# A change to a kernel

A Trainium2 kernel in Tile. Each change is traced through the code before it is run; then its result is given, and at the end why.

## The inputs

From the reference program:

~~~python
D_MODEL = 1024
BATCH = 1
SEQ = 1024
DEPTH = 1
CHUNK = 64
PLE_DIM = 256
ROPE_THETA = 10000.0
NORM_EPS = 1e-6
GLA_HEADS = 4
GLA_WIDTH = D_MODEL // 2
GLA_DK = GLA_WIDTH // 2 // GLA_HEADS
GLA_DV = GLA_WIDTH // GLA_HEADS
GLA_GATE_RANK = 16
GLA_GATE_NORM = 16.0
DIFF_HEADS = 4
DIFF_WIDTH = D_MODEL - GLA_WIDTH
DIFF_DV = DIFF_WIDTH // DIFF_HEADS
DIFF_DQK = DIFF_DV // 2
Q_BLOCK = 128
D_FF = 256 * ((8 * D_MODEL // 3 + 255) // 256)
CONV_W = 3
IN_SIZES = (GLA_HEADS * GLA_DK, GLA_HEADS * GLA_DK, GLA_WIDTH, GLA_WIDTH, GLA_GATE_RANK,
            DIFF_WIDTH, DIFF_WIDTH, DIFF_WIDTH)
IN_COLS = sum(IN_SIZES)
kernel_name = "hymba_gla_diffattn_convffn_ple"
_first_inputs = setup_inputs
_narrow_inputs = setup_inputs
~~~

The reference program's inputs, by name, type and shape:

~~~text
x: float32 [1, 1024, 1024]
p: float32 [1, 1, 1024, 256]
positions: int32 [1, 1024]
norm_mix: float32 [1, 1024]
w_in: float32 [1, 1024, 3088]
w_a_up: float32 [1, 16, 256]
b_a: float32 [1, 256]
gla_norm: float32 [1, 512]
lam_q1: float32 [1, 64]
lam_k1: float32 [1, 64]
lam_q2: float32 [1, 64]
lam_k2: float32 [1, 64]
diff_norm: float32 [1, 512]
w_out: float32 [1, 1024, 1024]
norm_ffn: float32 [1, 1024]
w_up: float32 [1, 1024, 5632]
conv_w: float32 [1, 3, 5632]
conv_b: float32 [1, 5632]
w_down: float32 [1, 2816, 1024]
norm_ple: float32 [1, 1024]
w_ple_gate: float32 [1, 1024, 1024]
w_ple_proj: float32 [1, 256, 1024]
norm_final: float32 [1024]
~~~

## The kernel

This version passes the check below. Parts that the changes do not touch are left out, as marked.

~~~python
import heapq
from contextlib import ExitStack
import concourse.bass as bass
import concourse.tile as tile
from concourse import mybir
from concourse.masks import make_identity
from concourse._compat import with_exitstack
F32 = mybir.dt.float32
F32R = mybir.dt.float32r
I32 = mybir.dt.int32
BF16 = mybir.dt.bfloat16
AF = mybir.ActivationFunctionType
ALU = mybir.AluOpType
AX = mybir.AxisListType
PSUM = bass.MemoryType.PSUM
P = 128
# ... lines 17 to 23 stand in the diff
GLO = (0, 1)
M03 = 2
LATE = 1
EARLY = 5
PSC = 4
LASTQ = 6
WOD = 16.0
WOS = 2
SQA = 0
FILL_END = 4
ROWS = 6
PRI = [1, 2, 1, 4, 3, 2, 1, 1]
DEL = [1.5, 5.0, 4.0, 2.6]
LOW = ['wo2', 'pp', 'wpp']
T = 1024
D = 1024
KB = D // P
HALF = 512
# ... lines 42 to 44 left out
DFF = 2816
NJ = DFF // P
# ... lines 47 to 60 left out
class Line:
    def __init__(self):
        self.now, self.n = 0.0, 0
        self.free = {"A": 0.0, "V": 0.0, "G": 0.0}
        self.todo = {"A": [], "V": [], "G": []}
        self.done, self.held, self.alias = {}, {}, {}
    def op(self, eng, cols, fn, prio=2, after=(), delay=0.0, key=None):
        self.n += 1
        key = key or self.n
        o = [eng, 0.07 + cols * {"A": 0.00087, "V": 0.00104, "G": 0.0023}[eng], fn, prio, list(after), self.now + delay, key]
        self.place(o)
        return key
# ... lines 73 to 96 left out
    def mark(self, key, t):
        self.done[key] = t
        for o in self.held.pop(key, []):
            self.place(o)
    def step(self, cost):
        self.now += cost
        while self.next(self.now):
            pass
    def need(self, *keys):
        for key in keys:
            while key not in self.done:
                if not self.next(1e9):
                    raise ValueError(key)
            self.now = max(self.now, self.done[key] + 0.1)
@with_exitstack
def kernel_body(ctx: ExitStack, tc: tile.TileContext, a, out, dbg=None):
    nc = tc.nc
    act, dve, pool, pe, sp = nc.scalar, nc.vector, nc.gpsimd, nc.tensor, nc.sync
    def mm(o, l, r, start, stop):
        return pe.matmul(o, l, r, start=start, stop=stop)
    def mm3(o, lh, ll, rh, rl, start, stop):
        mm(o, lh, rh, start, False)
        mm(o, lh, rl, False, False)
        mm(o, ll, rh, False, stop)
    def split(raw, hi, lo, lo_eng=None):
        act.copy(hi, raw)
        (lo_eng or dve).tensor_sub(lo, raw, hi.bitcast(F32))
    cst = ctx.enter_context(tc.tile_pool(name="cst", bufs=1))
    dram = ctx.enter_context(tc.tile_pool(name="dram", bufs=1, space=bass.MemoryType.DRAM))
    wp = ctx.enter_context(tc.tile_pool(name="wp", bufs=2))
    xu = ctx.enter_context(tc.tile_pool(name="xu", bufs=16))
    sm = ctx.enter_context(tc.tile_pool(name="sm", bufs=3))
    def ctile(shape, dt=F32, name="c"):
        wcnt[0] += 1
        return wp.tile(shape, dt, name=f"{name}{wcnt[0]}", tag="c", bufs=2)
# ... lines 132 to 134 left out
    ones_d = ones_r.bitcast(F32)
# ... lines 136 to 151 left out
    def after(ins):
# ... lines 153 to 157 left out
    wcnt = [0]
    def xt(shape, dt=F32R):
        wcnt[0] += 1
        return xu.tile(shape, dt, name=f"xt{wcnt[0]}", tag="xu")
    def raw_tile(src, shape):
        t = wp.tile(shape, F32, name=f"raw{wcnt[0]}", tag="raw")
# ... lines 164 to 166 left out
    def load_w(src, shape, lo_eng=None, new=None):
        raw = raw_tile(src, shape)
        n = wcnt[0]
        if new is None:
            hi = wp.tile(shape, F32R, name=f"wh{n}", tag="w", bufs=8)
            lo = wp.tile(shape, F32R, name=f"wl{n}", tag="w", bufs=8)
        else:
            hi, lo = new(0), new(1)
# ... lines 175 to 180 left out
    pp_d = dram.tile([2, 4, P, 2, HALF], F32, name="pp_d")
# ... lines 182 to 184 left out
    with ExitStack() as ph:
        r1 = ph.enter_context(tc.tile_pool(name="r1", bufs=1, side="right"))
        pd = ph.enter_context(tc.tile_pool(name="pd", bufs=2, space=PSUM))
        pm = ph.enter_context(tc.tile_pool(name="pm", bufs=1, space=PSUM))
        pn = ph.enter_context(tc.tile_pool(name="pn", bufs=1, space=PSUM))
        rstd = cst.tile([P, T], F32, name="rstd")
# ... lines 191 to 213 left out
        with tc.tile_pool(name="st", bufs=1, side="right") as st:
# ... lines 215 to 228 left out
            for h in range(2):
                acc = st.tile([P, HALF], F32, name="acc", bufs=2)
                g_ps = [pb.tile([P, HALF], F32, name=f"gps{i}", tag="gv") for i in range(4)]
                for kp in range(4):
                    raw = st.tile([P, 2, HALF], F32, name="xraw", bufs=4)
                    if h == 0 and kp < FIRST:
                        wraw = wp.tile([P, 2, HALF], F32, name=f"wraw{kp}", tag="raw")
                        wcnt[0] += 1
                        hi, lo = (wp.tile([P, 2, HALF], F32R, name=f"{n}{wcnt[0]}", tag="w", bufs=8) for n in ("wh", "wl"))
# ... lines 238 to 261 left out
                    sq = st.tile([P, 2, HALF], F32, name="sq", bufs=2)
# ... lines 263 to 268 left out
                    if kp == 3:
                        ms = pm.tile([P, HALF], F32, name=f"ms{h}", tag="m")
# ... lines 271 to 327 left out
        with ExitStack() as gs:
# ... lines 329 to 365 left out
            S = [None, None]
# ... lines 367 to 409 left out
            def mix(h, hp, qf, qb, kf, kbt, kdT, dec):
# ... lines 411 to 415 left out
                    at = g.tile([P, 2, P], F32, name="at", bufs=2)
# ... lines 417 to 450 left out
                for e in range(2):
                    hd = 2 * hp + e
                    last = e == 1
                    sq = g.tile([P, HALF], F32, name="sb" if last else "gsq")
# ... lines 455 to 458 left out
                    ms = pm.tile([P, HALF], F32, name="gms", tag="m")
# ... lines 460 to 504 left out
        def yt(shape, dt=F32R):
            wcnt[0] += 1
            return yu.tile(shape, dt, name=f"yt{wcnt[0]}", tag="yu")
# ... lines 508 to 552 left out
    pd = ctx.enter_context(tc.tile_pool(name="pd2", bufs=2, space=PSUM, reuse_waits="tile"))
    pt = ctx.enter_context(tc.tile_pool(name="pt", bufs=1, space=PSUM, reuse_waits="tile"))
    hs, U = [[], []], {}
    def hblk(h, fb):
        return hs[h][fb // 2][:, fb % 2]
    sqs = {}
    def proj2(h, sq_tile):
        hs_ = slice(h * HALF, (h + 1) * HALF)
        for q in range(4):
            hs[h].append((xt if h else yt)([P, 2, HALF], F32))
            sp.dma_start(hs[h][q], h1_d[h, q])
        for fb in range(KB):
            q, b = divmod(fb, 2)
            fs = slice(fb * P, (fb + 1) * P)
            if fb > 1:
                line.need(("h", h, fb - 2))
            ps = pd.tile([P, HALF], F32, name="psw2", tag="d")
            for k in range(4):
                mm3(ps, wo2[k][0][:, fs], wo2[k][1][:, fs], od[k][0][:, hs_], od[k][1][:, hs_], k == 0, k == 3)
                line.step(0.68)
                if k < 3:
                    yield
            def add(fb=fb, q=q, b=b, ps=ps):
                dve.tensor_add(hblk(h, fb), hblk(h, fb), ps)
                if b:
                    sp.dma_start(h2_d[h, q], hs[h][q])
# ... lines 579 to 585 stand in the diff
                if not (h and q == 3):
                    k_ = line.op("G", HALF, lambda q=q: pool.tensor_add(sqs[h, q][:, 0], sqs[h, q][:, 0], sqs[h, q][:, 1]),
                                 1, (k_,), key=("sq", h, 0) if q == 0 else None)
                    if q:
                        line.op("G", HALF, lambda q=q: pool.tensor_add(sqs[h, q][:, 0], sqs[h, q][:, 0], sqs[h, q - 1][:, 0]),
                                1, (k_, ("sq", h, q - 1)), key=("sq", h, q))
            yield
    def rooted(key, ms, rs, new):
        tmp = []
        def sqr():
            tmp.append(new())
            act.activation(tmp[0], rs, AF.Square)
        k_ = None
        for e, fn in (
                ("A", lambda: act.activation(rs, ms, AF.Ln, bias=epsc)),
                ("A", lambda: act.activation(rs, rs, AF.Exp, scale=-0.5)),
                ("A", sqr),
                ("V", lambda: dve.scalar_tensor_tensor(out=tmp[0], in0=ms, scalar=EPS, in1=tmp[0],
                                                       op0=ALU.add, op1=ALU.mult)),
                ("V", lambda: dve.scalar_tensor_tensor(out=rs, in0=tmp[0], scalar=3.0, in1=rs,
# ... lines 606 to 611 stand in the diff
    sched.enter_context(tc.manual_schedule(engines={pe.engine, act.engine, dve.engine}))
    with ExitStack() as ph:
        ap_ = ph.enter_context(tc.tile_pool(name="at1", bufs=1, side="right", reuse_waits="tile"))
        aq = ph.enter_context(tc.tile_pool(name="at2", bufs=1, side="right", reuse_waits="tile"))
        pS = ph.enter_context(tc.tile_pool(name="pS", bufs=2, space=PSUM, reuse_waits="tile"))
        po = ph.enter_context(tc.tile_pool(name="po2", bufs=1, space=PSUM, reuse_waits="tile"))
        nrow = ap_.tile([1, 2, 64], BF16, name="nrow")
# ... lines 619 to 628 stand in the diff
                sp.dma_start(raw, src)
            else:
                raw = raw_tile(src, shape)
            two = [lambda t: t[:, 0:HALF], lambda t: t[:, HALF:T]] if len(shape) == 2 else [lambda t: t[:, 0], lambda t: t[:, 1]]
            hl = []
            def do(f):
                if not hl:
                    hl.extend((new(shape), new(shape)))
                    store(*hl)
                act.copy(f(hl[0]), f(raw))
            for i, f in enumerate(two):
                mid = line.op("A", HALF, lambda f=f: do(f), prio, (wait,) if wait else (), delay + 0.5 * i)
                le, lo_ = ("G", pool) if key[0] in LOW else ("V", dve)
                line.op(le, HALF, lambda f=f: lo_.tensor_sub(f(hl[1]), f(raw), f(hl[0]).bitcast(F32)), prio, (mid,),
                        key=key if i else None)
# ... lines 644 to 665 left out
        def score(w, hd, j, i, mp):
            qb = 2 * j + i
            W = (qb + 1) * P
            if mp == 0:
                w.append([sm.tile([P, 2], F32, name="ssum"), None])
# ... lines 671 to 695 left out
            k_ = line.op("V", W, lambda: dve.tensor_reduce(out=nb, in_=s[:, 0:W], op=ALU.max, axis=AX.X, negate=True), 2)
# ... lines 697 to 721 left out
            line.op("V", wid, lambda: dve.tensor_sub(tl[:, 0:wid], tp[:, 0:wid], th[:, 0:wid].bitcast(F32)), 0, (k_,),
                    key=("t", hd, j, kp))
# ... lines 724 to 740 left out
        def squares(hd, j, o):
            sq = ap_.tile([P, 256], F32, name="asq", tag="aon", bufs=4)
            osb = ap_.tile([P, 256], F32, name="osb", tag="aon", bufs=4)
            k_ = line.op("V", 256, lambda: dve.tensor_copy(osb, o), PRI[0], key=("o", hd, j))
# ... lines 745 to 747 left out
        def normed(hd, j, ms, osb, sq):
            line.need(("s", hd, j), ("o", hd, j))
            mm(ms, ones_d, sq, True, True)
            on = ap_.tile([P, 256], F32, name="aon", tag="aon", bufs=4)
            oc = slice(j * 256, (j + 1) * 256)
            oh, ol = od[hd]
            def scaled():
                dve.scalar_tensor_tensor(out=osb, in0=osb, scalar=dfs[:, hd:hd + 1], in1=sq,
                                         op0=ALU.mult, op1=ALU.mult)
                if dbg:
                    sp.dma_start(dbg["od"][hd, :, oc], osb)
            line.step(0.45)
            k_ = None
            for e, fn in (
                    ("A", lambda: act.activation(sq, ms, AF.Ln, bias=leps)),
                    ("A", lambda: act.activation(sq, sq, AF.Exp, scale=-0.5)),
                    ("V", lambda: dve.scalar_tensor_tensor(out=sq, in0=ms, scalar=mlim, in1=sq,
                                                           op0=ALU.is_lt, op1=ALU.mult)),
                    ("A", lambda: act.activation(on, sq, AF.Square)),
                    ("V", lambda: dve.scalar_tensor_tensor(out=on, in0=ms, scalar=leps, in1=on,
                                                           op0=ALU.add, op1=ALU.mult)),
                    ("V", lambda: dve.scalar_tensor_tensor(out=sq, in0=on, scalar=3.0, in1=sq,
                                                           op0=ALU.subtract, op1=ALU.mult)),
                    ("V", scaled)):
                k_ = line.op(e, 256, fn, 1, (k_,) if k_ else ())
            k_ = line.op("A", 256, lambda: act.copy(oh[:, oc], osb), PRI[4], (k_,))
            line.op("V", 256, lambda: dve.tensor_sub(ol[:, oc], osb, oh[:, oc].bitcast(F32)), 3, (k_,), key=("n", hd, j))
            issued.add((hd, j))
        def load_part(h):
            load_split(a["w_ple_proj"][h], [P, 2, HALF], yt, DEL[0], lambda hi, lo: wpp.update({h: (hi, lo)}),
                       ("wpp", h), PRI[2], yt)
            load_split(a["pT"][h], [P, 2, HALF], yt, DEL[1], lambda hi, lo: pp.update({h: (hi, lo)}), ("pp", h), PRI[2],
                       wait=("wpp", h))
        def beside():
            wo = {}
            for tbs in ((0,), (1,), (2,), (3,), (4,), (5,), (6, 7)):
                line.need(*[("e", tb - 2) for tb in tbs if tb > 1])
                ps = [pd.tile([P, HALF], F32, name="pst", tag="d") for tb in tbs]
                for kb in range(KB):
                    for t_, tb in zip(ps, tbs):
                        tm(t_, dvw, tb, (kb,))
                        line.step(0.64)
                        if (tb, kb % 2) == (7, 1):
                            line.mark(("dvw", kb // 2), line.now)
                            if kb == 3:
                                line.need(*[("e", tb) for tb in range(ROWS)])
                                load_v(1, 0, ROWS)
                        if tbs[0] == 6 and tb == 6 and kb % 2 == 0:
                            k = kb // 2
                            load_split(a["w_out"][k * P:(k + 1) * P, :], [P, D], wt, DEL[3],
                                       lambda hi, lo, k=k: wo.update({k: (hi, lo)}), ("wo", k), PRI[3], wait=("dvw", k))
                        if (kb, tb) != (KB - 1, tbs[-1]):
                            yield
                for t_, tb in zip(ps, tbs):
                    diff_v_end(tb, t_)
                yield
            line.need(*[("wo", k) for k in range(4)])
            for h in range(2):
                r = raw_tile(a["xT"][h, 0], [P, 2, HALF])
                for q in range(4):
                    for b in range(2):
                        fs = slice((2 * q + b) * P, (2 * q + b + 1) * P)
                        ps = pd.tile([P, HALF], F32, name="psw", tag="d")
                        for k in range(4):
                            mm3(ps, wo[k][0][:, fs], wo[k][1][:, fs], og[k][h][0], og[k][h][1], k == 0, k == 3)
                            line.step(0.64)
                            if k < 3:
                                yield
                        def add(h=h, q=q, b=b, ps=ps, r=r):
                            dve.tensor_add(r[:, b], r[:, b], ps)
                            if b:
                                sp.dma_start(h1_d[h, q], r)
                        line.op("V", 512, add, PRI[5], key=("w", h, q, b))
                        if b == 0 and q < 3:
                            if h and q == 0:
                                line.need(("pp", 0))
                            rn = raw_tile(a["xT"][h, q + 1], [P, 2, HALF])
                        yield
# ... lines 826 to 850 stand in the diff
            for _ in proj2(0, lambda q: aq.tile([P, 2, HALF], F32, name="sq3", tag=("p1024", "p1")[q % 2])):
                yield
        issued = set()
        more = beside()
        steps = [(hd, j) for hd in range(4) for j in range(4)]
        ws = [[] for _ in steps]
        def work(n, ahead):
            items = []
            if ahead < len(steps):
                hd, j = steps[ahead]
                for i in range(2):
                    for mp in range(2):
                        items.append(((2 * j + i + 1) * 0.107, lambda i=i, mp=mp: score(ws[ahead], hd, j, i, mp)))
# ... lines 864 to 870 left out
        def run(items):
            for _, f in items:
# ... lines 873 to 891 left out
        for n, (hd, j) in enumerate(steps):
# ... lines 893 to 901 left out
            if n == 12:
                for k in range(4):
                    load_split(a["w_out"][(4 + k) * P:(5 + k) * P, :], [P, D], wt, WOD + WOS * k,
                               lambda hi, lo, k=k: wo2.update({k: (hi, lo)}), ("wo2", k), 5, yt)
# ... lines 906 to 925 left out
        for _ in more:
            pass
        line.need(("sq", 0, 3))
    ph = ctx.enter_context(ExitStack())
    fp = ph.enter_context(tc.tile_pool(name="fp", bufs=1, side="right", reuse_waits="tile"))
    cwt = fp.tile([P, 2 * NJ, 4], F32, name="cwt")
    sp.dma_start(cwt, a["conv"])
    dve.tensor_scalar(out=gfin, in0=gfin, scalar1=-0.5, scalar2=None, op0=ALU.mult)
    pu = tc.alloc_tile_pool(name="pu", bufs=5, space=PSUM, reuse_waits="tile")
    NP = 2
    def stile(shape=(P, T), dt=F32):
        wcnt[0] += 1
        return fp.tile(list(shape), dt, name=f"s{wcnt[0]}", tag="s", bufs=4)
# ... lines 939 to 947 stand in the diff
        def hi():
            hl.extend((new([P, 2, HALF]), new([P, 2, HALF])))
            act.copy(hl[0], src())
        k_ = line.op("A", T, hi, prio, after)
        line.op("V", T, lambda: dve.tensor_sub(hl[1], src(), hl[0].bitcast(F32)), prio, (k_,), key=(name, q))
    def scaled(h, q):
        k_ = None
        for b in range(2):
            fb = 2 * q + b
            k_ = line.op("V", HALF, lambda fb=fb: dve.scalar_tensor_tensor(
                out=hblk(h, fb), in0=hblk(h, fb), scalar=gffn[:, fb:fb + 1], in1=rstd[:, h * HALF:(h + 1) * HALF],
                op0=ALU.mult, op1=ALU.mult), 1, (("r", h),) + ((k_,) if k_ else ()), key=("x", h, q) if b else None)
    def sums():
        b11, b21, b12, b22 = hs[0][0:2], hs[0][2:4], hs[1][0:2], hs[1][2:4]
        t1 = {}
        for q in range(2):
            scaled(1, q)
            def sub(q=q):
                t1[q] = xt([P, 2, HALF], F32)
                dve.tensor_sub(t1[q], b12[q], b11[q])
            line.op("V", T, sub, 1, (("x", 1, q),), key=("t1", q))
            operand("T1", q, lambda q=q: t1[q], xt, (("t1", q),))
        for q in range(2):
            scaled(1, 2 + q)
            operand("B22", q, lambda q=q: b22[q], xt, (("x", 1, 2 + q),), 2)
        for q in range(2):
            line.op("V", T, lambda q=q: dve.tensor_sub(b12[q], b22[q], b12[q]), 3, (("t1", q), ("x", 1, 2 + q)), key=("t3", q))
            operand("T3", q, lambda q=q: b12[q], xt, (("t3", q), ("T1", 0), ("T1", 1)), 3)
        for q in range(2):
            line.op("V", T, lambda q=q: dve.tensor_add(b11[q], b12[q], b11[q]), 4, (("t3", q), ("B11", q)), key=("t2", q))
            operand("T2", q, lambda q=q: b11[q], xt, (("t2", q), *[(n, i) for n in ("B22", "T3") for i in range(2)]), 4)
        for q in range(2):
            line.op("V", T, lambda q=q: dve.tensor_sub(b21[q], b21[q], b11[q]), 5, (("t2", q), ("B21", q)), key=("t4", q))
# ... lines 981 to 1026 stand in the diff
    def bank(key):
        if len(last_read) >= 5:
            line.need(last_read[-5])
        last_read.append(key)
        return pu.tile([P, HALF], F32, name="psu", tag="u")
    def product(n, name, ps, more=False):
        w, c, u = PRODUCTS[name]
        line.need(("w", w, n))
        wh, wl = W[n][w]
        for kb in range(4):
            line.need((u, kb // 2))
            uh, ul = U[u][kb // 2]
            for l, r, i in ((wh, uh, 0), (wh, ul, 1), (wl, uh, 2)):
                pe.matmul(ps, l[:, c + kb], r[:, kb % 2], start=(kb, i) == (0, 0) and not more, stop=(kb, i) == (3, 2),
                          skip_group_check=more)
            line.step(0.68)
        line.mark((name, n), line.now)
    S = {}
    def first_tile(n):
        S[n, 0] = stile()
    def evict1(n, x):
        def copy():
            first_tile(n)
            act.copy(S[n, 0][:, HALF:T], x)
        line.op("A", HALF, copy, 0, ((("cv", n - 2),) if n > 1 else ()) + ((("cg", n - 2),) if n > 1 else ()), key=("s1", n))
    def evict_c11(n, x):
        line.op("A", HALF, lambda: act.copy(S[n, 0][:, 0:HALF], x), 0, (("s1", n),), key=("C11", n))
    def add_to(n, i, lo, ps, key, after, src=None):
        def fn():
            if (n, i) not in S:
                S[n, i] = stile()
            o = S[n, i][:, lo:lo + HALF]
            j, l = src or (i, lo)
            dve.tensor_add(o, S[n, j][:, l:l + HALF], ps)
        line.op("V", HALF, fn, 0, after, key=key)
    def conv(n):
        c_ = {}
        def taps(i, name, after):
            blk = n + i * NJ
            def first():
                c_[i] = ctile([P, T])
                act.activation(c_[i], S[n, i], AF.Identity, scale=cwt[:, blk, 2:3], bias=cwt[:, blk, 3:4])
            k_ = line.op("A", T, first, 1, after + ((("mul", n - 1),) if n else ()))
            for d in (1, 2):
                k_ = line.op("V", T * 1.05, lambda d=d: dve.scalar_tensor_tensor(
                    out=c_[i][:, d:T], in0=S[n, i][:, 0:T - d], scalar=cwt[:, blk, 2 - d:3 - d], in1=c_[i][:, d:T],
                    op0=ALU.mult, op1=ALU.add), 2, (k_,), key=(name, n) if d == 2 else None)
        taps(1, "cv", (("C21", n), ("C22", n)))
        taps(0, "cg", (("C11", n), ("C12", n)))
        k_ = line.op("A", T, lambda: act.activation(c_[0], c_[0], AF.Gelu_apprx_tanh), 1, (("cg", n),))
        def mul():
# ... lines 1078 to 1094 stand in the diff
        def c22():
            o = S[n, 1][:, HALF:T]
# ... lines 1097 to 1102 stand in the diff
        add_to(n, 0, HALF, z, ("C12", n), (("C21", n),))
        conv(n)
    def pair(n, then=None):
        y = bank(("U2", n))
        product(n, "P6", y)
        if then:
            then(0)
        x = bank(("C11", n))
        product(n, "P1", x)
        evict1(n, x)
        add_to(n, 0, HALF, y, ("U2", n), (("s1", n),))
        w = bank(("C21", n))
        product(n, "P7", w)
        add_to(n, 1, HALF, w, ("U3", n), (("U2", n),), (0, HALF))
        z = bank(("C12", n))
        product(n, "P5", z)
        add_to(n, 1, HALF, z, ("C22", n), (("U3", n),))
        line.need(("s1", n))
        product(n, "P2", x, True)
        evict_c11(n, x)
        line.need(("U3", n))
        if then:
            then(1)
        product(n, "P4", w, True)
# ... lines 1127 to 1131 left out
    G = {}
    def load_j(j, new_g, new_w, raw_g, delay):
        rg = raw_g()
# ... lines 1135 to 1137 left out
        for key, raw, new in (("dw", rw, new_w), ("dg", rg, new_g)):
            hl = []
            G[key, j] = hl
            def hi(hl=hl, raw=raw, new=new):
                hl.extend((new([P, T], F32R), new([P, T], F32R)))
                act.copy(hl[0], raw)
            k_ = line.op("A", T, hi, 3, delay=delay)
            line.op("V", T, lambda hl=hl, raw=raw: dve.tensor_sub(hl[1], raw, hl[0].bitcast(F32)), 3, (k_,), key=(key, j))
    def down_mm(ps, j, h, fb, start, stop):
        line.need(("dg", j), ("dw", j))
        (gh, gl), (dh, dl) = G["dg", j], G["dw", j]
        hs_, fs = slice(h * HALF, (h + 1) * HALF), slice(fb * P, (fb + 1) * P)
        mm3(ps, dh[:, fs], dl[:, fs], gh[:, hs_], gl[:, hs_], start, stop)
        line.step(0.68)
    nb = [0]
    def down_add(h, fb, ps, key):
        line.op("V", HALF, lambda: dve.tensor_add(hblk(h, fb), hblk(h, fb), ps), 0, key=key)
    def down_group(js, first=False, then=None):
        jobs = [(h, fb) for h in range(2) for fb in range(KB)]
        if first:
            group, jobs = jobs[:5], jobs[5:]
            ps = {}
            for x in group:
                nb[0] += 1
                ps[x] = bank(("down", nb[0]))
            for j in js:
                for x in group:
                    down_mm(ps[x], j, *x, j == js[0], j == js[-1])
            for i, x in enumerate(group):
                down_add(*x, ps[x], ("down", nb[0] - 4 + i))
        for i, (h, fb) in enumerate(jobs):
            nb[0] += 1
            ps = bank(("down", nb[0]))
            for j in js:
                down_mm(ps, j, h, fb, j == js[0], j == js[-1])
# ... lines 1173 to 1183 stand in the diff
            line.step(0.86)
# ... lines 1185 to 1227 stand in the diff
            if i == 0 and n + 1 < NJ:
                raws_up(n + 1)
                prep_cd(n + 1, 3, delay=4.0)
                prep_a(n + 1, 3, delay=8.0)
# ... lines 1232 to 1241 stand in the diff
        js.append(list(range(j0, j0 + c)))
        j0 += c
# ... lines 1244 to 1259 stand in the diff
            sp.dma_start(hs[h][q], h2_d[h, q])
    sgen = lambda: stile()
    down_group(js[0], True, lambda: load_group(1, sgen, 8.0))
    down_group(js[1], then=lambda: load_group(2, sgen, 6.0))
    down_group(js[2], then=lambda: load_group(3, sgen, 8.0))
    down_group(js[3], then=lambda: (load_group(4, sgen, 6.0), load_group(5, sgen, 6.0)))
    line.step(1000)
    prev, gts = ([(*G["dg", j], *G["dw", j]) for j in js[i]] for i in (4, 5))
    pu.release()
    pg = ph.enter_context(tc.tile_pool(name="pg", bufs=5, space=PSUM, reuse_waits="tile"))
    tab3 = act.preload_act_table_set(LN_EXP)
    line = Line()
    raws = {}
    def fetch(fb):
        raws[fb] = raw_tile(a["w_gate"][fb], [P, KB, P])
    def gate_split(fb, delay=0.0):
        lo_eng = "G" if fb in GLO else "V"
        def do():
            if fb in (2, 3):
                hl = [dtile((P, KB, P), F32R) for _ in range(2)]
            elif fb in (4, 5):
                hl = [xt([P, KB, P]) for i in range(2)]
            else:
                wcnt[0] += 1
                hl = [wp.tile([P, KB, P], F32R, name=f"wg{wcnt[0]}_{i}", tag="w", bufs=8) for i in range(2)]
            wg[fb] = hl
            act.copy(hl[0], raws[fb])
        k_ = line.op("A", T, do, 3, delay=delay)
        line.op(lo_eng, T, lambda: (pool if lo_eng == "G" else dve).tensor_sub(wg[fb][1], raws[fb], wg[fb][0].bitcast(F32)),
                3, (k_,), key=("gw", fb))
    nd = [0]
    def down_block(h, fb, gs, then=None):
        hs_ = slice(h * HALF, (h + 1) * HALF)
        fs = slice(fb * P, (fb + 1) * P)
# ... lines 1294 to 1297 left out
        ps = pg.tile([P, HALF], F32, name="psg", tag="g") if early else pd.tile([P, HALF], F32, name="psf", tag="d")
# ... lines 1299 to 1301 left out
        k_ = line.op("V", HALF, lambda: dve.tensor_add(hblk(h, fb), hblk(h, fb), ps), 0, key=("d", nd[0]))
# ... lines 1303 to 1305 left out
    def last_down(h, fb):
        def then(k_):
            if fb % 2 == 0:
                vv[h].append(tuple((xt if h else yt)([P, 2, HALF]) for _ in range(2)))
            hi, lo = (x[:, fb % 2] for x in vv[h][-1])
            k1 = line.op("A", HALF, lambda: act.activation(hi, hblk(h, fb), AF.Copy, scale=gple[:, fb:fb + 1]), 1, (k_,))
            line.op("V", HALF, lambda: dve.scalar_tensor_tensor(
                out=lo, in0=hblk(h, fb), scalar=gple[:, fb:fb + 1], in1=hi.bitcast(F32), op0=ALU.mult,
                op1=ALU.subtract), 1, (k1,), key=("v", h, fb))
            if fb % 2:
                q = fb // 2
                st = norm.setdefault(h, {})
                def square():
                    st[q] = stile((P, 2, HALF))
                    act.activation(st[q], hs[h][q], AF.Square)
                k1 = line.op("A", T, square, 2, (k_,) + ((("sq", h, q - 1),) if q > 1 else ()))
                k1 = line.op("G", HALF, lambda: pool.tensor_add(st[q][:, 0], st[q][:, 0], st[q][:, 1]), 1, (k1,),
                             key=("sq", h, q) if q == 0 else None)
                if q:
                    line.op("G", HALF, lambda: pool.tensor_add(st[q][:, 0], st[q][:, 0], st[q - 1][:, 0]), 1,
                            (k1, ("sq", h, q - 1)), key=("sq", h, q))
        down_block(h, fb, gts, then)
    def mean(h):
        line.need(("sq", h, 3))
        st = norm[h]
        st["ms"] = pt.tile([P, HALF], F32, name="ms3", tag="t")
# ... lines 1332 to 1344 left out
        k_ = line.op("A", W, ln, 0)
        k_ = line.op("A", W, ex, 0, (k_,))
        k_ = line.op("A", W, sqr, 0, (k_,))
        k_ = line.op("V", W, lambda: dve.scalar_tensor_tensor(out=tmp[0], in0=ms, scalar=EPS, in1=tmp[0],
                                                              op0=ALU.add, op1=ALU.mult), 0, (k_,))
        line.op("V", W, lambda: dve.scalar_tensor_tensor(out=rs, in0=tmp[0], scalar=3.0, in1=rs,
                                                         op0=ALU.subtract, op1=ALU.mult), 0, (k_,), key=key)
    ng, free = [0], []
    def gate(h, c0, c1, fb, st):
        W = c1 - c0
# ... lines 1355 to 1370 left out
        W = c1 - c0
# ... lines 1372 to 1390 left out
        k_ = line.op("V", W, scale, 1, [("r", h, 0)] + free[-2:-1], key=gkey)
        k_ = line.op("A", W, tanh, 1, (k_, st["root"]))
        k_ = line.op("V", W, lambda: dve.scalar_tensor_tensor(out=sg[0], in0=sg[0], scalar=1.0, in1=pr,
                                                              op0=ALU.add, op1=ALU.mult), 1, (k_,))
        k_ = line.op("V", W, lambda: dve.scalar_tensor_tensor(out=o, in0=sg[0], scalar=0.5, in1=o,
                                                              op0=ALU.mult, op1=ALU.add), 1, (k_,))
        free.append(k_ if fb == 0 else ("a", h, c0, fb))
        k_ = line.op("V" if fb == KB - 1 else "A", W, square, 1, (k_,), key=("q", h, c0, fb))
        if fb and not (end and fb >= LASTQ):
            e = "V" if end or fb > 5 else "G"
            line.op(e, W, lambda: (dve if e == "V" else pool).tensor_add(st["acc"], st["acc"], sg[0]),
                    2, (k_, ("q", h, c0, fb - 1) if fb == 1 else ("a", h, c0, fb - 1)), key=("a", h, c0, fb))
        if end and fb >= LASTQ:
            st["last", fb] = sg
    def mean2(h, c0, c1, st):
        st["ms"] = pt.tile([P, HALF], F32, name="ms4", tag="t")[:, 0:c1 - c0]
# ... lines 1407 to 1417 left out
        W = c1 - c0
# ... lines 1419 to 1425 left out
        for fb in range(KB):
# ... lines 1427 to 1443 left out
    with tc.manual_schedule(engines={pool.engine}):
# ... lines 1445 to 1448 left out
        for fb in range(KB):
# ... lines 1450 to 1452 left out
        for fb in range(KB):
# ... lines 1454 to 1459 left out
        part = PARTS[0]
        st = {}
        ready = []
        for fb in range(KB):
# ... lines 1464 to 1482 left out
        for fb in range(4, KB):
            x = gate(*part, fb, st)
            added(*part, fb, st, *x)
        for part_n in PARTS[1:]:
# ... lines 1487 to 1494 left out
            part, st = part_n, sn
# ... lines 1496 to 1506 left out
def layout(i):
# ... lines 1508 to 1519 left out
    for pr in range(2):
        for base in (1552, 2064):
            for xx in range(2):
                cols = np.concatenate([base + 64 * (4 * pr + j) + 32 * xx + ar(32) for j in range(4)])
# ... lines 1524 to 1526 left out
    conv = np.concatenate([np.asarray(i["conv_w"])[0], np.asarray(i["conv_b"])], axis=0)
# ... lines 1528 to 1561 left out
~~~

## The check

Each version is built for the chip and then run in the instruction-level simulator with its race detector on. The run must end, and the outputs must be finite and agree with the reference within bounds. A version can fail by a data race, a semaphore race, a deadlock, NaN or inf, wrong values, a read of memory that it has not written, or a refusal by the build. The simulator fills memory that was never written with NaN and refuses most reads of bytes that still belong to an earlier tile. Tile gives a tile its slot at its first write; tiles of one tag take their slots in the order in which the code first writes them, while other ready work may be reordered; a deadlock over slots is found when the kernel is built.

## Change 1, to the kernel above

~~~diff
--- before.py
+++ after.py
@@ -17,7 +17,7 @@
 WARM = 9
 FIRST = 1
 GAK = 0
-FILL = [10, 8, 6, 15, 12, 13, 6, 10, 12, 9, 7, 10, 10, 6, 7, 9, 11, 8]
+FILL = [10, 8, 6, 15, 12, 13, 6, 9, 10, 8, 6, 9, 9, 7, 5, 6, 5, 8]
 SHARE = [1.19, 3.5999999999999996]
 CV = 4
 PARTS = ((0, 0, 512), (1, 0, 256), (1, 256, 512))
@@ -579,7 +579,7 @@
             def square(q=q):
                 sqs[h, q] = sq_tile(q)
                 act.activation(sqs[h, q], hs[h][q], AF.Square)
-            k_ = line.op("V", HALF, add, 1, key=("h", h, fb))
+            k_ = line.op("V", HALF, add, 0, key=("h", h, fb))
             if b:
                 k_ = line.op("A", T, square, 1, (k_,) + ((("sq", h, q - 1),) if q > 1 else ()),
                              key=("sq", h, 3) if h and q == 3 else None)
@@ -606,6 +606,72 @@
                                                        op0=ALU.subtract, op1=ALU.mult))):
             k_ = line.op(e, HALF, fn, 0, (k_,) if k_ else ())
         line.op("V", 0, lambda: None, 0, (k_,), key=key)
+    pp, wpp = {}, {}
+    def embedding(c, new, cost):
+        for h in range(2):
+            line.need(("pp", h), ("wpp", c))
+            for q in (2 * c, 2 * c + 1):
+                r = new([P, 2, HALF])
+                for b in range(2):
+                    fs = slice((2 * (q % 2) + b) * P, (2 * (q % 2) + b + 1) * P)
+                    ps = pd.tile([P, HALF], F32, name="psp", tag="d")
+                    for k in range(2):
+                        mm3(ps, wpp[c][0][:, k, fs], wpp[c][1][:, k, fs], pp[h][0][:, k], pp[h][1][:, k],
+                            k == 0, k == 1)
+                        line.step(cost)
+                        if k < 1:
+                            yield
+                    def copy(h=h, q=q, b=b, ps=ps, r=r):
+                        act.copy(r[:, b], ps)
+                        if b:
+                            sp.dma_start(pp_d[h, q], r)
+                    line.op("A", HALF, copy, PRI[6], key=("y", h, q, b))
+                    yield
+        line.mark(("emb", c), line.now)
+    def wt(shape, dt=F32R):
+        wcnt[0] += 1
+        return wp.tile(shape, dt, name=f"wt{wcnt[0]}", tag="w", bufs=8)
+    W = {}
+    def raws_up(n, new=None, which=(0, 1)):
+        for i in which:
+            t = (new or dtile)((P, KB, P))
+            sp.dma_start(t, a["w_up"][n + i * NJ])
+            W.setdefault(n, {})["raw", i] = t
+    def parted(n, name, src, shape, new, prio, after, delay):
+        cols = shape[1] * shape[2]
+        hl = []
+        W[n][name] = hl
+        def hi():
+            hl.extend(new())
+            act.copy(hl[0], src())
+        k_ = line.op("A", cols, hi, prio, after, delay)
+        line.op("V", cols, lambda: dve.tensor_sub(hl[1], src(), hl[0].bitcast(F32)), prio, (k_,), key=("w", name, n))
+    def prep_a(n, prio=3, delay=0.0, new=None, after=()):
+        parted(n, "a", lambda: W[n]["raw", 0], (P, KB, P), new or (lambda: (yt([P, KB, P]), yt([P, KB, P]))), prio, after, delay)
+    def prep_b(n, prio=3, after=(), delay=0.0):
+        def new():
+            t = dtile((P, 2, 4, P), F32R)
+            return t[:, 0], t[:, 1]
+        parted(n, "b", lambda: W[n]["raw", 1][:, 4:8], (P, 4, P), new, prio, after, delay)
+    def prep_cd(n, prio=3, after=(), delay=0.0, new=None, late=()):
+        new = new or raw_like
+        rg, rv = W[n]["raw", 0], W[n]["raw", 1]
+        s_ = {}
+        def s1():
+            s_["c"] = new((P, KB, P))
+            dve.tensor_add(s_["c"][:, 0:4], rv[:, 0:4], rv[:, 4:8])
+        k_ = line.op("V", HALF, s1, prio, after, delay)
+        k_ = k2 = line.op("V", HALF, lambda: dve.tensor_sub(s_["c"][:, 4:8], s_["c"][:, 0:4], rg[:, 0:4]), prio, (k_,), delay)
+        parted(n, "c", lambda: s_["c"], (P, KB, P), lambda: (wt([P, KB, P]), wt([P, KB, P])), prio, (k_, *late), delay)
+        def s3():
+            s_["d"] = new((P, KB, P))
+            dve.tensor_sub(s_["d"][:, 0:4], rg[:, 0:4], rv[:, 0:4])
+        k_ = line.op("V", HALF, s3, prio, (k2,), delay)
+        k_ = line.op("V", HALF, lambda: dve.tensor_sub(s_["d"][:, 4:8], rg[:, 4:8], s_["c"][:, 4:8]), prio, (k_,), delay)
+        parted(n, "d", lambda: s_["d"], (P, KB, P), lambda: (wt([P, KB, P]), wt([P, KB, P])), prio, (k_, *late), delay)
+    def raw_like(shape):
+        wcnt[0] += 1
+        return wp.tile(list(shape), F32, name=f"raw{wcnt[0]}", tag="raw")
     wo2 = {}
     dvw = [load_w(a["wtm"][1, i], [P, 2, HALF]) for i in range(4)]
     sched = ctx.enter_context(ExitStack())
@@ -619,10 +685,6 @@
         pool.memset(nrow[:, 0], 1.0)
         pool.memset(nrow[:, 1], NEG)
         line = Line()
-        pp, wpp = {}, {}
-        def wt(shape):
-            wcnt[0] += 1
-            return wp.tile(shape, F32R, name=f"wt{wcnt[0]}", tag="w", bufs=8)
         def load_split(src, shape, new, delay, store, key, prio=4, via=None, wait=None):
             if via:
                 raw = via(shape, F32)
@@ -826,25 +888,10 @@
                     r = rn
                 line.need(("w", h, 3, 1))
                 load_part(h)
-            for h, c in ((0, 0), (1, 0), (0, 1), (1, 1)):
-                line.need(("pp", h), ("wpp", c))
-                for q in (2 * c, 2 * c + 1):
-                    r = wp.tile([P, 2, HALF], F32, name="ppo", tag="raw")
-                    for b in range(2):
-                        fs = slice((2 * (q % 2) + b) * P, (2 * (q % 2) + b + 1) * P)
-                        ps = pd.tile([P, HALF], F32, name="psp", tag="d")
-                        for k in range(2):
-                            mm3(ps, wpp[c][0][:, k, fs], wpp[c][1][:, k, fs], pp[h][0][:, k], pp[h][1][:, k],
-                                k == 0, k == 1)
-                            line.step(0.64)
-                            if k < 1:
-                                yield
-                        def copy(h=h, q=q, b=b, ps=ps, r=r):
-                            act.copy(r[:, b], ps)
-                            if b:
-                                sp.dma_start(pp_d[h, q], r)
-                        line.op("A", 512, copy, PRI[6], key=("y", h, q, b))
-                        yield
+            for _ in embedding(0, raw_like, 0.64):
+                yield
+            raws_up(0, raw_like)
+            prep_a(0, 4, 6.0)
             while (3, 1) not in issued:
                 yield
             line.need(*[("n", k, i) for i in range(2) for k in range(4)], *[("wo2", k) for k in range(4)])
@@ -939,9 +986,6 @@
     def dtile(shape=(P, T), dt=F32):
         wcnt[0] += 1
         return fp.tile(list(shape), dt, name=f"d{wcnt[0]}", tag="d", bufs=4)
-    def wt(shape, dt=F32R):
-        wcnt[0] += 1
-        return wp.tile(shape, dt, name=f"wt{wcnt[0]}", tag="w", bufs=8)
     def operand(name, q, src, new, after, prio=1):
         hl = []
         U.setdefault(name, {})[q] = hl
@@ -981,46 +1025,6 @@
         done4 = [(n, i) for n in ("t4", "T2") for i in range(2)]
         for q in range(2):
             operand("T4", q, lambda q=q: b21[q], yt, (*done4, *((("T4", 0), ("P2", 0)) if q else ())), 5)
-    W = {}
-    def raws_up(n, which=(0, 1)):
-        for i in which:
-            t = dtile((P, KB, P))
-            sp.dma_start(t, a["w_up"][n + i * NJ])
-            W.setdefault(n, {})["raw", i] = t
-    def parted(n, name, src, shape, new, prio, after, delay):
-        cols = shape[1] * shape[2]
-        hl = []
-        W[n][name] = hl
-        def hi():
-            hl.extend(new())
-            act.copy(hl[0], src())
-        k_ = line.op("A", cols, hi, prio, after, delay)
-        line.op("V", cols, lambda: dve.tensor_sub(hl[1], src(), hl[0].bitcast(F32)), prio, (k_,), key=("w", name, n))
-    def prep_a(n, prio=3, delay=0.0):
-        parted(n, "a", lambda: W[n]["raw", 0], (P, KB, P), lambda: (yt([P, KB, P]), yt([P, KB, P])), prio, (), delay)
-    def prep_b(n, prio=3, after=(), delay=0.0):
-        def new():
-            t = dtile((P, 2, 4, P), F32R)
-            return t[:, 0], t[:, 1]
-        parted(n, "b", lambda: W[n]["raw", 1][:, 4:8], (P, 4, P), new, prio, after, delay)
-    def prep_cd(n, prio=3, after=(), delay=0.0):
-        rg, rv = W[n]["raw", 0], W[n]["raw", 1]
-        s_ = {}
-        def s1():
-            s_["c"] = raw_like((P, KB, P))
-            dve.tensor_add(s_["c"][:, 0:4], rv[:, 0:4], rv[:, 4:8])
-        k_ = line.op("V", HALF, s1, prio, after, delay)
-        k_ = k2 = line.op("V", HALF, lambda: dve.tensor_sub(s_["c"][:, 4:8], s_["c"][:, 0:4], rg[:, 0:4]), prio, (k_,), delay)
-        parted(n, "c", lambda: s_["c"], (P, KB, P), lambda: (wt([P, KB, P]), wt([P, KB, P])), prio, (k_,), delay)
-        def s3():
-            s_["d"] = raw_like((P, KB, P))
-            dve.tensor_sub(s_["d"][:, 0:4], rg[:, 0:4], rv[:, 0:4])
-        k_ = line.op("V", HALF, s3, prio, (k2,), delay)
-        k_ = line.op("V", HALF, lambda: dve.tensor_sub(s_["d"][:, 4:8], rg[:, 4:8], s_["c"][:, 4:8]), prio, (k_,), delay)
-        parted(n, "d", lambda: s_["d"], (P, KB, P), lambda: (wt([P, KB, P]), wt([P, KB, P])), prio, (k_,), delay)
-    def raw_like(shape):
-        wcnt[0] += 1
-        return wp.tile(list(shape), F32, name=f"raw{wcnt[0]}", tag="raw")
     PRODUCTS = {"P1": ("a", 0, "B11"), "P2": ("a", 4, "B21"), "P3": ("d", 4, "B22"), "P4": ("b", 0, "T4"),
                 "P5": ("c", 0, "T1"), "P6": ("c", 4, "T2"), "P7": ("d", 0, "T3")}
     last_read = []
@@ -1078,17 +1082,53 @@
             dve.tensor_mul(c_[0], c_[0], c_[1])
             sp.dma_start(g_d[n], c_[0])
         line.op("V", T, mul, 2, (k_, ("cv", n)), key=("mul", n))
-    def pair_first(n):
+    def first_pairs(then):
+        ns, z, w, y = (0, 1), {}, {}, {}
+        for n in ns:
+            z[n] = bank(("C12", n))
+            product(n, "P5", z[n])
+            def keep(n=n):
+                S[n, 1] = stile()
+                act.copy(S[n, 1][:, HALF:T], z[n])
+            line.op("A", HALF, keep, 0, key=("s5", n))
+        for n in ns:
+            line.need(("s5", n))
+            product(n, "P3", z[n], True)
+        then()
+        for n in ns:
+            w[n] = bank(("C21", n))
+            product(n, "P7", w[n])
+        for n in ns:
+            y[n] = pd.tile([P, HALF], F32, name="psu", tag="d")
+            product(n, "P6", y[n])
+            add_to(n, 0, HALF, y[n], ("U2", n), (("s1", n),))
+            def c22(n=n):
+                o = S[n, 1][:, HALF:T]
+                dve.tensor_add(o, o, S[n, 0][:, HALF:T])
+            line.op("V", HALF, c22, 0, (("U2", n), ("s5", n)), key=("c22", n))
+            add_to(n, 1, HALF, w[n], ("C22", n), (("c22", n),))
+        for n in ns:
+            line.need(("C22", n))
+            product(n, "P4", w[n], True)
+            add_to(n, 1, 0, w[n], ("C21", n), (("U2", n),), (0, HALF))
+            add_to(n, 0, HALF, z[n], ("C12", n), (("C21", n),))
+            conv(n)
+    def last_pair(n, then):
         z = bank(("C12", n))
         product(n, "P5", z)
         def keep():
             S[n, 1] = stile()
             act.copy(S[n, 1][:, HALF:T], z)
-        line.op("A", HALF, keep, 0, key=("s5", n))
+        line.op("A", HALF, keep, 0, (("cv", n - 2), ("cg", n - 2)), key=("s5", n))
+        then(0)
         w = bank(("C21", n))
         product(n, "P7", w)
         line.need(("s5", n))
         product(n, "P3", z, True)
+        then(1)
+        x = bank(("C11", n))
+        product(n, "P1", x)
+        evict1(n, x)
         y = bank(("U2", n))
         product(n, "P6", y)
         add_to(n, 0, HALF, y, ("U2", n), (("s1", n),))
@@ -1097,6 +1137,9 @@
             dve.tensor_add(o, o, S[n, 0][:, HALF:T])
         line.op("V", HALF, c22, 0, (("U2", n), ("s5", n)), key=("c22", n))
         add_to(n, 1, HALF, w, ("C22", n), (("c22", n),))
+        then(2)
+        product(n, "P2", x, True)
+        evict_c11(n, x)
         line.need(("C22", n))
         product(n, "P4", w, True)
         add_to(n, 1, 0, w, ("C21", n), (("U2", n),), (0, HALF))
@@ -1173,11 +1216,10 @@
             down_add(h, fb, ps, ("down", nb[0]))
             if then and i == 0:
                 then()
-    raws_up(0)
-    prep_a(0, 3, 4.0)
-    prep_b(0, 3, (), 5.0)
+    prep_cd(0, 5, new=dtile, late=(("wo2",),))
+    raws_up(1, which=(0,))
     for n, _ in enumerate(proj2(1, lambda q: stile((P, 2, HALF)))):
-        if n == 8:
+        if n == 3:
             line.need(("sq", 0, 3))
             ms = pt.tile([P, HALF], F32, name="ms3", tag="t")
             mm(ms, ones_d, sqs[0, 3][:, 0], True, True)
@@ -1185,43 +1227,43 @@
             rooted(("r", 0), ms, rstd[:, 0:HALF], lambda: stile()[:, 0:HALF])
             for q in range(4):
                 scaled(0, q)
-                operand(("B11", "B21")[q // 2], q % 2, lambda q=q: hs[0][q], yt, (("x", 0, q),), 2)
-        if n == 12:
-            raws_up(1, (0,))
-            prep_a(1, 3, 4.0)
-    x = [None, None]
-    x[0] = bank(("C11", 0))
-    product(0, "P1", x[0])
-    evict1(0, x[0])
-    line.need(("sq", 1, 2))
-    ms = pt.tile([P, HALF], F32, name="ms3", tag="t")
-    mm(ms, ones_d, sqs[1, 2][:, 0], True, False)
-    line.need(("sq", 1, 3))
-    for b in range(2):
-        mm(ms, ones_d, sqs[1, 3][:, b], False, b == 1)
-    line.step(2.6)
-    rooted(("r", 1), ms, rstd[:, HALF:T], lambda: stile()[:, 0:HALF])
-    sums()
-    prep_cd(0, 2)
-    line.need(("s1", 0))
-    product(0, "P2", x[0], True)
-    evict_c11(0, x[0])
-    x[1] = bank(("C11", 1))
-    product(1, "P1", x[1])
-    evict1(1, x[1])
-    line.need(("s1", 1))
-    product(1, "P2", x[1], True)
-    evict_c11(1, x[1])
+                operand(("B11", "B21")[q // 2], q % 2, lambda q=q: hs[0][q], yt,
+                        (("x", 0, q), *((("emb", 1),) if q > 1 else ())), 2)
+    line.mark(("wo2",), line.now)
+    prep_a(1, 3, 0.0, lambda: (dtile((P, KB, P), F32R), dtile((P, KB, P), F32R)), (("w", "d", 0),))
+    x = []
+    for n in range(2):
+        x.append(bank(("C11", n)))
+        product(n, "P1", x[n])
+        evict1(n, x[n])
+        if n == 0:
+            line.need(("sq", 1, 2))
+            ms = pt.tile([P, HALF], F32, name="ms3", tag="t")
+            mm(ms, ones_d, sqs[1, 2][:, 0], True, False)
+            line.need(("sq", 1, 3))
+            for b in range(2):
+                mm(ms, ones_d, sqs[1, 3][:, b], False, b == 1)
+            line.step(2.6)
+            rooted(("r", 1), ms, rstd[:, HALF:T], lambda: stile()[:, 0:HALF])
+            sums()
     line.need(("w", "d", 0))
-    raws_up(1, (1,))
+    raws_up(1, which=(1,))
     prep_cd(1, 6, (), 4.0)
-    pair_first(0)
-    prep_b(1, 4)
-    line.need(("w", "d", 1))
-    raws_up(2)
-    for f in (prep_cd, prep_a):
-        f(2, 3, delay=6.0)
-    pair_first(1)
+    for _ in embedding(1, ctile, 0.68):
+        pass
+    for n in range(2):
+        line.need(("s1", n))
+        product(n, "P2", x[n], True)
+        evict_c11(n, x[n])
+    prep_b(0, 2)
+    def ahead2():
+        line.need(("w", "b", 0), ("w", "d", 1))
+        prep_b(1, 2)
+        line.need(("w", "b", 1))
+        raws_up(2)
+        for f in (prep_cd, prep_a):
+            f(2, 7, delay=6.0)
+    first_pairs(ahead2)
     prep_b(2, 3)
     def ahead(n):
         def then(i):
@@ -1232,10 +1274,9 @@
             elif i == 1:
                 pass
         return then
-    for n in range(2, NJ):
+    for n in range(2, NJ - 1):
         pair(n, ahead(n))
-        if n + 1 < NJ:
-            prep_b(n + 1, 1)
+        prep_b(n + 1, 1)
     groups = [(6, 0), (3, 1), (6, 0), (3, 1), (2, 2), (2, 3)]
     js, j0 = [], 0
     for c, _ in groups:
@@ -1244,16 +1285,17 @@
     low = lambda shape: xt(shape)
     def low_w(k):
         return wt if k < 4 else xt
-    def load_group(i, raw_g, gap):
+    def load_group(i, raw_g, gap, part=slice(None)):
         kind = groups[i][1]
-        for k, j in enumerate(js[i]):
+        for k, j in list(enumerate(js[i]))[part]:
             if kind == 0:
                 load_j(j, xt, low_w(k), raw_g, gap * k)
             elif kind == 1:
                 load_j(j, yt, yt if k == 0 else dtile, raw_g, gap * k)
             else:
                 load_j(j, xt, xt if kind == 2 else wt, raw_g, gap * k)
-    load_group(0, dtile, 5.0)
+    last_pair(NJ - 1, lambda i: load_group(0, dtile, 0.0, slice(i - 1, i)) if i else None)
+    load_group(0, dtile, 3.0, slice(2, None))
     for h in range(2):
         hs[h] = [yt([P, 2, HALF], F32) for _ in range(4)]
         for q in range(4):
~~~

### Trace

1. The diff, in order.
 - `FILL` gets new counts, and `add` in `proj2` goes to priority 0.
 - `embedding`, `wt`, `W`, `raws_up`, `parted`, `prep_*` and `raw_like` move up; `new`, `late` and `after` are added.
 - `beside` keeps `embedding(0, raw_like, 0.64)` and then calls `raws_up(0, raw_like)` and `prep_a(0, 4, 6.0)`.
 - `first_pairs` and `last_pair` replace `pair_first`. They touch `pu` tag "u", `pd` tag "d" and the "s" tiles.
 - The opening of the FFN is reordered. `prep_cd(0)` uses tag "d", `prep_a(1)` uses tag "d", `embedding(1, ctile, 0.68)` uses tag "c", and B21 waits for `("emb", 1)`.
 - `load_group` gains `part`; the main loop ends at NJ-2 = 20.

2. Names. `embedding` uses `pd`, which is already the "pd2" pool where it is now defined. It also uses `line`, which is bound before the first call, and `ctile`, which exists at call time. The same `line` serves the FFN, since `proj2(1)` still needs `("sq", 0, 3)`, so `("pp", h)` and `("wpp", 1)` are known. Closed.

3. FILL. The changed entries sum to 99 before and 82 after, 17 fewer. The removed half of the embedding has 2*2*2*2 = 16 yields. Any remainder is drained by `for _ in more: pass`. The counts set the pacing.

4. Embedding coverage. c=0 gives q 0,1 for h 0,1; c=1 gives q 2,3. All eight `pp_d[h, q]` are written. `r` is [P,2,HALF] F32, 4 KiB, the same as a `ctile([P, T])`. Tag "c" has 2 slots and four tiles pass through it, each freed by its DMA. `act.copy` from PSUM to SBUF is legal. `pd` has two slots; the PE waits for the copy that frees one, and no ACT copy depends on a later PE tile.

5. yt slots. The count of `yu` is left out. Old peak by the printed users: hs[0] 4, a0 2, a1 2, B11 4, B21 4 = 16. New, at n == 3: hs[0] 4, pp and wpp[1] 6, a0 2, B11 4 = 16. B21 could overflow this, but its operand waits for `("emb", 1)`, after which 6 go: 14. T4 q=0 takes two after T2 frees hs[0][0:2]; T4 q=1 waits `("P2", 0)`. That peaks at 16 again. No excess over the old peak.

6. Tag "d", 4 slots. `raws_up(1, which=(0,))` takes one, and c0 and d0 sums take two. `prep_a(1)` wants two more while raw(1,0) is live: does the fifth tile deadlock? Its `after` is `("w", "d", 0)`. d's final difference reads c0, and the low half of d is queued after c's, so both sums are free or freed by work already queued. Then a1 hi and lo, raw(1,0) and raw(1,1) fill 4. `prep_b(0, 2)` needs one; it is queued after both P2 products, the last readers of a1. `prep_b(1)` takes the other. `raws_up(2)` follows `line.need(("w", "b", 1))`, when raw(1,*) are free. `prep_b(2)` follows P4(0), which frees b0. Closed.

7. Tag "w", 8 slots. wo2 hi and lo take 8. c0 and d0 operands wait for `("wo2",)`, marked after the `proj2(1)` loop. Then c0, d0, c1, d1 take 8. c2 needs two: `prep_cd(2)` has delay 6.0, and P7(0) and P7(1) take 5.44, freeing d0 and d1. Closed.

8. Tag "raw", 2 slots. Raw(0,0) and raw(0,1) sit there from the attention phase, and raw(0,1) is read last by `prep_b(0, 2)`. `prep_cd(1, 6, (), 4.0)` is queued earlier and takes two "raw" tiles through `raw_like`. c1's sum takes raw(0,0)'s slot. Does d1's sum (`s3`) reach DVE before `prep_b(0)`'s subtraction? If so, DVE would wait for a slot that a later DVE instruction frees, a deadlock. c1's slot cannot serve, since the last `tensor_sub` of d reads `s_["c"]`.

9. Timing of that, with t = 0 at `sums()`. Root r1 occupies about 2.7. P1(1) steps 2.72, then `prep_cd(1)` is queued, startable at 6.7. DVE work at better priority: eight scaled halves 4.8, t1 2.2, T1, B22, T3 and T2 low halves 9.1, t3 and t2 4.5, about 20.6, keeping DVE busy to about 23. Embedding 1 ends at 2.7 + 10.9 = 13.6; B21's operands (priority 2) add another 2.2 of DVE work before P2(0), and t4 and T4 priority 5 follow. Both P2 end near 21.5, when `prep_b(0)` enters at priority 2. s3(1) at priority 6 is behind it unless dependency gaps let three half-width operations through. This closes on the estimate, not on an explicit key; `Line.next` is left out.

10. PSUM "u", 5 slots. Order: C11(0), C11(1), C12(0), C12(1), C21(0), C21(1). The sixth needs `last_read[-5]` = C11(0), already queued. y uses "d" of `pd`, outside the list. Pair 2: U2 needs C11(1), C11 needs C12(0), both exist. `last_pair`: C12(21) needs C12(19), C21 needs U2(20), C11 needs C11(20), U2 needs C21(20). All exist.

11. Accumulation. z: P5, copied by `keep`, then `line.need(("s5", n))` before P3 with `start` False. w: P7, read by C22, then `line.need(("C22", n))` before P4. x: P1, read by s1, then P2; in `last_pair` U2's add needs s1, and P2's accumulation reaches x only behind P1, with Tile ordering it against the s1 copy of the same tile. As the Trainium skill's PSUM page says, one group's first matmul clears a bank's bits, and here each open group has its own bank. Values: C22 = P5+P1+P6+P7, C21 = P1+P6+P7+P4, C12 = P1+P6+P5+P3, the same sums as `pair`.

12. Tag "s", 4 slots. S[0,0], S[1,0], S[0,1], S[1,1] fill it after the squares are gone. Pair 2 waits on cv and cg of 0; `last_pair`'s `keep` waits on those of 19. Closed.

13. Moving the mean from n == 8 to n == 3 reads `sqs[0, 3]` earlier, with `("sq", 0, 3)` already required at the end of attention. The PE work ahead of it is only fb 0. Closed.

14. Tail. n = 20 runs `ahead` and `prep_b(21, 1)`, so all weights of 21 exist. `load_group` parts 0:1, 1:2 and 2: cover js[0] once. T1 tiles end with P5(21) and B22 with P3(21), before `then(1)` wants xt tiles.

15. Weighing. No certain fault was found. The riskiest access is d1's sum taking raw(0,1)'s "raw" slot, closed by priority 6 against `prep_b(0, 2)` and by the DVE backlog. If that fails, the result would be a deadlock at build. The forecast is a pass.

Verdict before the run: it passes the check (chance of passing: 70 in 100).

### Result

The version passed the check. It also gave the right result on a Trainium2 chip.

## Why change 1 passed

A near version deadlocked:

~~~text
DeadlockException: Deadlock detected!
Tile wt133_4645 (needed by I-4647, InstTensorCopy from kernel.py::679) is waiting for a slot of tag 'w' of pool 'wp' (bufs=8); all of that tag's slots are held by wt121_4589, wt122_4590, wt127_4626, wt128_4627, wt129_4633, wt130_4634, wt131_4637, wt132_4638.
If the tiles on a line above must be live at the same time, raise bufs= for their tag or give some of them another tag.
  line 1602, in kernel: with tile.TileContext(nc) as tc:
~~~

From that version to this one (the hunks that bear on the fault; 8 others are left out):

~~~diff
--- before.py
+++ after.py
@@ -607,4 +607,26 @@
             k_ = line.op(e, HALF, fn, 0, (k_,) if k_ else ())
         line.op("V", 0, lambda: None, 0, (k_,), key=key)
+    pp, wpp = {}, {}
+    def embedding(c, new, cost):
+        for h in range(2):
+            line.need(("pp", h), ("wpp", c))
+            for q in (2 * c, 2 * c + 1):
+                r = new([P, 2, HALF])
+                for b in range(2):
+                    fs = slice((2 * (q % 2) + b) * P, (2 * (q % 2) + b + 1) * P)
+                    ps = pd.tile([P, HALF], F32, name="psp", tag="d")
+                    for k in range(2):
+                        mm3(ps, wpp[c][0][:, k, fs], wpp[c][1][:, k, fs], pp[h][0][:, k], pp[h][1][:, k],
+                            k == 0, k == 1)
+                        line.step(cost)
+                        if k < 1:
+                            yield
+                    def copy(h=h, q=q, b=b, ps=ps, r=r):
+                        act.copy(r[:, b], ps)
+                        if b:
+                            sp.dma_start(pp_d[h, q], r)
+                    line.op("A", HALF, copy, PRI[6], key=("y", h, q, b))
+                    yield
+        line.mark(("emb", c), line.now)
     def wt(shape, dt=F32R):
         wcnt[0] += 1
@@ -815,4 +836,9 @@
             line.op("V", 256, lambda: dve.tensor_sub(ol[:, oc], osb, oh[:, oc].bitcast(F32)), 3, (k_,), key=("n", hd, j))
             issued.add((hd, j))
+        def load_part(h):
+            load_split(a["w_ple_proj"][h], [P, 2, HALF], yt, DEL[0], lambda hi, lo: wpp.update({h: (hi, lo)}),
+                       ("wpp", h), PRI[2], yt)
+            load_split(a["pT"][h], [P, 2, HALF], yt, DEL[1], lambda hi, lo: pp.update({h: (hi, lo)}), ("pp", h), PRI[2],
+                       wait=("wpp", h))
         def beside():
             wo = {}
@@ -856,14 +882,13 @@
                         line.op("V", 512, add, PRI[5], key=("w", h, q, b))
                         if b == 0 and q < 3:
+                            if h and q == 0:
+                                line.need(("pp", 0))
                             rn = raw_tile(a["xT"][h, q + 1], [P, 2, HALF])
                         yield
                     r = rn
                 line.need(("w", h, 3, 1))
-            for c in range(2):
-                load_split(a["w_ple_proj"][c], [P, 2, HALF], wt, DEL[0], lambda hi, lo, c=c: wpp.update({c: (hi, lo)}),
-                           ("wpp", c), PRI[2])
-                praw.append(ctile([P, 2, HALF]))
-                sp.dma_start(praw[c], a["pT"][c])
-            line.need(("wpp", 0), ("wpp", 1))
+                load_part(h)
+            for _ in embedding(0, raw_like, 0.64):
+                yield
             raws_up(0, raw_like)
             prep_a(0, 4, 6.0)
@@ -1191,33 +1217,6 @@
             if then and i == 0:
                 then()
-    def embedding():
-        for i, (h, c) in enumerate(((0, 0), (0, 1), (1, 0), (1, 1))):
-            line.need(("pp", h), ("wpp", c))
-            for q in (2 * c, 2 * c + 1):
-                r = ctile([P, 2, HALF])
-                for b in range(2):
-                    fs = slice((2 * (q % 2) + b) * P, (2 * (q % 2) + b + 1) * P)
-                    ps = pd.tile([P, HALF], F32, name="psp", tag="d")
-                    for k in range(2):
-                        mm3(ps, wpp[c][0][:, k, fs], wpp[c][1][:, k, fs], pp[h][0][:, k], pp[h][1][:, k],
-                            k == 0, k == 1)
-                        line.step(0.68)
-                        if k < 1:
-                            yield
-                    def copy(h=h, q=q, b=b, ps=ps, r=r):
-                        act.copy(r[:, b], ps)
-                        if b:
-                            sp.dma_start(pp_d[h, q], r)
-                    line.op("A", 512, copy, 0, key=("y", h, q, b))
-                    yield
-    def split_p(h):
-        hl = []
-        def hi():
-            hl.extend((xt([P, 2, HALF]), xt([P, 2, HALF])))
-            pp[h] = hl
-            act.copy(hl[0], praw[h])
-        k_ = line.op("A", T, hi, 5)
-        line.op("G", T, lambda: pool.tensor_sub(hl[1], praw[h], hl[0].bitcast(F32)), 5, (k_,), key=("pp", h))
-    prep_cd(0, 5, new=dtile)
+    prep_cd(0, 5, new=dtile, late=(("wo2",),))
+    raws_up(1, which=(0,))
     for n, _ in enumerate(proj2(1, lambda q: stile((P, 2, HALF)))):
         if n == 3:
@@ -1229,42 +1228,41 @@
             for q in range(4):
                 scaled(0, q)
-                operand(("B11", "B21")[q // 2], q % 2, lambda q=q: hs[0][q], yt, (("x", 0, q),), 2)
-        if n == 20:
-            line.need(("w", "d", 0))
-            raws_up(1)
-            prep_b(0, 6)
-            prep_a(1, 4, 4.0)
-    split_p(0)
-    split_p(1)
-    x = [None, None]
-    x[0] = bank(("C11", 0))
-    product(0, "P1", x[0])
-    evict1(0, x[0])
-    line.need(("s1", 0))
-    product(0, "P2", x[0], True)
-    evict_c11(0, x[0])
-    line.need(("sq", 1, 2))
-    ms = pt.tile([P, HALF], F32, name="ms3", tag="t")
-    mm(ms, ones_d, sqs[1, 2][:, 0], True, False)
-    line.need(("sq", 1, 3))
-    for b in range(2):
-        mm(ms, ones_d, sqs[1, 3][:, b], False, b == 1)
-    line.step(2.6)
-    rooted(("r", 1), ms, rstd[:, HALF:T], lambda: stile()[:, 0:HALF])
-    sums()
-    x[1] = bank(("C11", 1))
-    product(1, "P1", x[1])
-    evict1(1, x[1])
-    line.need(("s1", 1))
-    product(1, "P2", x[1], True)
-    evict_c11(1, x[1])
+                operand(("B11", "B21")[q // 2], q % 2, lambda q=q: hs[0][q], yt,
+                        (("x", 0, q), *((("emb", 1),) if q > 1 else ())), 2)
+    line.mark(("wo2",), line.now)
+    prep_a(1, 3, 0.0, lambda: (dtile((P, KB, P), F32R), dtile((P, KB, P), F32R)), (("w", "d", 0),))
+    x = []
+    for n in range(2):
+        x.append(bank(("C11", n)))
+        product(n, "P1", x[n])
+        evict1(n, x[n])
+        if n == 0:
+            line.need(("sq", 1, 2))
+            ms = pt.tile([P, HALF], F32, name="ms3", tag="t")
+            mm(ms, ones_d, sqs[1, 2][:, 0], True, False)
+            line.need(("sq", 1, 3))
+            for b in range(2):
+                mm(ms, ones_d, sqs[1, 3][:, b], False, b == 1)
+            line.step(2.6)
+            rooted(("r", 1), ms, rstd[:, HALF:T], lambda: stile()[:, 0:HALF])
+            sums()
+    line.need(("w", "d", 0))
+    raws_up(1, which=(1,))
     prep_cd(1, 6, (), 4.0)
-    for _ in embedding():
+    for _ in embedding(1, ctile, 0.68):
         pass
-    prep_b(1, 6)
-    raws_up(2)
-    for f in (prep_cd, prep_a):
-        f(2, 7, delay=6.0)
-    first_pairs()
+    for n in range(2):
+        line.need(("s1", n))
+        product(n, "P2", x[n], True)
+        evict_c11(n, x[n])
+    prep_b(0, 2)
+    def ahead2():
+        line.need(("w", "b", 0), ("w", "d", 1))
+        prep_b(1, 2)
+        line.need(("w", "b", 1))
+        raws_up(2)
+        for f in (prep_cd, prep_a):
+            f(2, 7, delay=6.0)
+    first_pairs(ahead2)
     prep_b(2, 3)
     def ahead(n):
~~~

The place that the message names is tag "w" of `wp`: 8 slots, and the four `wo2` pairs take all 8, because `line.need(... *[("wo2", k) for k in range(4)])` comes before `proj2(0, ...)` and `proj2(1, ...)` reads them to its end.

The near version also loaded `w_ple_proj` with `wt`. Its `embedding()` ran after `proj2(1, ...)`, so 4 `wpp` tiles had to live through it: 4 + 8 = 12 tiles in 8 slots. The message fits this: by the hunk offsets line 679 is `act.copy(f(hl[0]), f(raw))` in `load_split`, and its tile `wt133` finds all 8 slots held. It does not say which are `wpp`; likely 4 are.

Here `load_part` puts `wpp` and `pp` into `yt`, as the passing kernel did, so "w" holds only `wo2` at that time. The space in `yt` is kept by running `embedding(0, raw_like, 0.64)` early and by making B21 wait for `("emb", 1)`. The next users, c0 and d0, enter "w" only after `line.mark(("wo2",), line.now)`, through `late=(("wo2",),)`. That `late` alone prevents a failure is not run. The rule, that tiles live together must not exceed `bufs`, comes from the message.

The trace in hindsight. Step 7 decided it: `wo2` fills 8 of 8 and `late` holds c0 and d0 back. Step 5 puts `wpp` in `yt`, but no step says why it must not be in "w". Step 5's "That peaks at 16 again" is false: T4 q=0 waits for t4 and T2, so hs[0][0:2] is gone, 14 - 2 + 2 = 14. Step 3's sums are false as worded: the changed `FILL` entries sum to 91 and 74, since 99 and 82 include the unchanged last 8; the difference of 17 holds. Step 5's pool size and step 9's order in `Line.next` rest on left-out lines. Step 11 leans on Tile for the s1 copy in `last_pair`; the copy must also be emitted before P2. `keep` already required cv and cg of 19, and P6 steps 2.72 in between, so priority 0 likely does it. The pass settles the "raw" and "d" slot doubts for this order only.

To carry over. When a phase is moved later past another that fills a tag, add those of the moved phase's still-unread operand tiles that have that tag to its count, and check what dependency holds back the tag's next users.
